# A change to a kernel

A Trainium2 kernel in Tile. Each change is traced through the code before it is run; then its result is given, and at the end why.

## The inputs

From the reference program:

~~~python
D_MODEL = 1024
BATCH = 1
SEQ = 256
DEPTH = 1
HEAD_DIM = 64
N_HEADS_FOX = 8
N_HEADS_DIL = 8
D_FOX = N_HEADS_FOX * HEAD_DIM
D_DIL = N_HEADS_DIL * HEAD_DIM
D_MIX = D_FOX + D_DIL
D_PROJ = 3 * D_FOX + 3 * D_DIL + N_HEADS_FOX
DIL_PATTERNS = ((128, 1), (512, 4), (2048, 16))
BLOCK = 128
ROPE_THETA = 10000.0
N_GROUPS = 4
EXPERTS_PER_GROUP = 8
N_EXPERTS = N_GROUPS * EXPERTS_PER_GROUP
TOP_K_INNER = 2
D_EXPERT = 512
EPS = 1e-6
NEG = -1e30
FORGET_BIAS_INIT = 3.0
CHUNK = 64
MIX_WIDTH = D_MODEL
LRU_WIDTH = MIX_WIDTH // 2
LRU_BLOCKS = 8
LRU_BLOCK = LRU_WIDTH // LRU_BLOCKS
CONV_WIDTH = 4
LRU_C = 8.0
ATT_WIDTH = MIX_WIDTH - LRU_WIDTH
ATT_HEADS = 8
ATT_HEAD_DIM = ATT_WIDTH // ATT_HEADS
LEFT_CHUNKS = 8
BAND_CHUNKS = LEFT_CHUNKS + 1
REL_CLIP = 128
MEM_LEN = 256
MEM_HEADS = 4
MEM_HEAD_DIM = D_MODEL // MEM_HEADS
PEER_HEADS = 8
N_KEYS = 128
N_EXPERTS_2 = N_KEYS * N_KEYS
PEER_TOPK = 16
PEER_KEY_DIM = 128
PEER_QUERY_DIM = 2 * PEER_KEY_DIM
PEER_BLOCK = 128
def setup_inputs(seed=0):
    out = dict(first_inputs(seed))
    for name, value in second_inputs(seed + 1).items():
        if name != "x":
            out[name + "_2"] = value
    return out
def setup_inputs(seed=0):
    import zlib
    import numpy as np
    out = dict(_drawn_inputs(seed))
    spreads = {}
    factors = {'q_norm_fox': 3.856,
     'k_norm_fox': 2.754,
     'k_norm_dil': 3.004,
     'b_router_group': 8.0,
     'b_router_expert': 4.252,
     'norm_mix_2': 2.795,
     'conv_b_2': 3.351,
     'gate_a_b_2': 8.0,
     'gate_x_b_2': 8.0,
     'norm_grp_a_2': 4.079,
     'norm_grp_b_2': 4.422,
     'norm_cross_2': 8.0,
     'norm_mem_2': 8.0,
     'norm_ffn_2': 23.165,
     'norm_final_2': 7.89}
    for name, (base, spread) in spreads.items():
        noise = np.random.default_rng([zlib.crc32(name.encode()), seed]).standard_normal(out[name].shape)
        drawn = base * np.exp(spread * noise) if base else spread * noise
        out[name] = __import__('jax').numpy.asarray(drawn.astype(out[name].dtype))
    for name, factor in factors.items():
        out[name] = (out[name] * factor).astype(out[name].dtype)
    return out
~~~

## The kernel

This version passes the check below. Parts that the changes do not touch are left out, as marked.

~~~python
from contextlib import ExitStack
import concourse.bass as bass
import concourse.tile as tile
from concourse import mybir
F32 = mybir.dt.float32
F32R = mybir.dt.float32r
BF = mybir.dt.bfloat16
F16 = mybir.dt.float16
I32 = mybir.dt.int32
U32 = mybir.dt.uint32
AF = mybir.ActivationFunctionType
OP = mybir.AluOpType
AX = mybir.AxisListType
PSUM = bass.MemoryType.PSUM
EPS = 1e-6
NEG = -1e30
CAP = 32
NSLOT = 3
NSLOT2 = 2
WL = 4
EXTRA = 4
EXTRA2 = 4
SPAN = (slice(0, 128), slice(128, 384))
def body(tc, A, out):
    nc = tc.nc
    pin = tc.keep_in_program_order
    V, S, G, T = nc.vector, nc.scalar, nc.gpsimd, nc.tensor
    es = ExitStack()
    pool = lambda **k: es.enter_context(tc.tile_pool(**k))
    keep = pool(name="keep", bufs=1)
    sm = pool(name="sm", bufs=3)
    weights = ExitStack()
    stream = weights.enter_context(tc.tile_pool(name="stream", bufs=NSLOT, side="right"))
    split = weights.enter_context(tc.tile_pool(name="split", bufs=4, side="right"))
    until = ExitStack()
    stream2 = until.enter_context(tc.tile_pool(name="stream2", bufs=NSLOT2, side="right"))
    psa = pool(name="psa", bufs=4, space=PSUM)
    banks = ExitStack()
    psb = banks.enter_context(tc.tile_pool(name="psb", bufs=4, space=PSUM))
    def bank(p="b", name=None):
        q = psa if p == "a" else psb
        return q.tile([128, 512], F32, name="ps" + p, tag="ps" + p)
    ring = [stream] * NSLOT + [stream2] * NSLOT2
    def new_slot(p=None):
        if p is None:
            p = ring.pop(0)
            if not hasattr(p, "tile"):
                return p
            ring.append(p)
        return p.tile([128, 2048], F32, name="slot", tag="slot")
    def keep_clock(n):
        ps = bank("b")
        for _ in range(n):
            pin(T.matmul(ps[:, 0:128], lhsT=onesq, rhs=onesq, start=True, stop=True))
    def half_slot(src, i, pieces=1):
        t = new_slot()
        n = 2048 // pieces
        for j in range(pieces):
            nc.sync.dma_start(out=t[:, j * n:(j + 1) * n], in_=src[i][:, j * n:(j + 1) * n])
        return t
    def slots(src):
        if isinstance(src, list):
            yield from src
            return
        for i in range(2):
            yield half_slot(src, i)
    x = keep.tile([128, 2, 1024], F32, name="x")
    col = keep.tile([128, A["col"].shape[1]], F32, name="col")
# ... lines 69 to 76 left out
    COL = {}
    at = 128
# ... lines 79 to 85 left out
    def new_parts():
        return [keep.tile([128, 8, 256], F32R, name=n, tag=n) for n in ("xh", "xl")]
    xh, xl = new_parts()
    onesq = keep.tile([128, 128], F32, name="onesq")
    G.memset(onesq, 1.0)
    R = keep.tile([128, 256], F32, name="R")
    sp8 = keep.tile([128, 4], F32, name="sp8")
    sm8 = keep.tile([128, 4], F32, name="sm8")
    def rsqrt(ms, scale, n):
        u = sm.tile([128, n], F32, tag="rs_u", name="rs_u")
        V.tensor_scalar(u, ms, scale, EPS, op0=OP.mult, op1=OP.add)
        y = sm.tile([128, n], F32, tag="rs_y", name="rs_y")
        S.activation(y, u, AF.Ln)
        S.activation(y, y, AF.Exp, scale=-0.5)
        a = sm.tile([128, n], F32, tag="rs_a", name="rs_a")
        V.tensor_tensor(a, y, y, op=OP.mult)
        V.tensor_tensor(a, a, u, op=OP.mult)
        V.tensor_scalar(a, a, -0.5, 1.5, op0=OP.mult, op1=OP.add)
        r = sm.tile([128, n], F32, tag="rs_r", name="rs_r")
        V.tensor_tensor(r, a, y, op=OP.mult)
        return r
    class InOrder:
        def __init__(self):
            self.last = None
        def __call__(self, ins):
            if self.last is not None:
                tc.add_manual_dep(ins.ins, self.last.ins.name, mybir.DependencyInfo(
                    mybir.DependencyClass.NoSync, mybir.DependencyReason.DATA), reason="in order")
            self.last = ins
            return ins
    class Steady:
        def __init__(self):
            self.order = InOrder()
        def __getattr__(self, name):
            return lambda *a, **k: self.order(getattr(V, name)(*a, **k))
    beside, beside2 = [], []
    def tick():
        for lane in (beside2, beside):
            while lane:
                try:
                    next(lane[0])
                    break
                except StopIteration:
                    lane.pop(0)
    def drain():
        while beside or beside2:
            tick()
    room = []
    def scratch(shape, dt, name):
        if room:
            p, bufs = room[-1]
            return p.tile(shape, dt, tag=name, name=name, bufs=bufs)
        return split.tile(shape, dt, tag="wh", name=name)
    class Norm:
        def __init__(self, gain, src=None):
            self.src = x if src is None else src
            self.gain = gain
            self.ss = sm.tile([128, 2, 2], F32, tag="ss", name="ss")
        def half(self, h, wait=0, p="b"):
            for _ in range(wait):
                yield
# ... lines 147 to 164 left out
        def whole(self):
            for h in range(2):
                for _ in self.half(h):
                    pass
        def factor(self):
            s = sm.tile([128, 2], F32, tag="ss1", name="ss1")
            V.tensor_tensor(s, self.ss[:, :, 0], self.ss[:, :, 1], op=OP.add)
            return rsqrt(s, 1.0 / 1024, 2)
    def hi_lo(src, hi, lo, sub, V=V):
        if sub in "VG":
            V.tensor_copy(hi, src)
        else:
            S.activation(hi, src, AF.Copy)
        (V if sub in "vV" else G).tensor_tensor(lo, src, hi, op=OP.subtract)
    def matmul3(ps, a, b, start, stop):
        T.matmul(ps, lhsT=a[0], rhs=b[0], start=start, stop=False)
        T.matmul(ps, lhsT=a[0], rhs=b[1], start=False, stop=False)
        T.matmul(ps, lhsT=a[1], rhs=b[0], start=False, stop=stop)
    def parts(w, i, sub, V=V):
        wh = split.tile([128, 512], F32R, tag="wh", name="wh")
        wl = split.tile([128, 512], F32R, tag="wl", name="wl", bufs=WL)
        hi_lo(w.rearrange("p (k n) -> p k n", k=4)[:, i], wh, wl, sub, V)
        return wh, wl
    def stream3(x2, w, k0, ps, start, stop, subs="vgvv", made=()):
        for i in range(4):
            tick()
            wh, wl = made[i] if i < len(made) else parts(w, i, subs[(k0 + i) % len(subs)])
            for t in range(2):
                tt = slice(t * 128, (t + 1) * 128)
                matmul3(ps[t], (x2[0][:, k0 + i, tt], x2[1][:, k0 + i, tt]), (wh, wl), start and i == 0, stop and i == 3)
    def proj3(x2, src, p="a", subs="vgvv"):
        ps = [bank(p), bank(p)]
        for h, w in enumerate(slots(src)):
            stream3(x2, w, 4 * h, ps, h == 0, h == 1, subs)
        return ps
    def projT(x2, src, evac, p="a", subs="vgvv", flush=False, later=False, V=V):
        s = list(slots(src))
        ps = [bank(p).rearrange("p (j n) -> p j n", j=2) for b in range(2)]
# ... lines 203 to 212 left out
        def take():
            for b in range(2):
                evac(b, ps[b])
            yield
# ... lines 217 to 221 left out
    def spread(r, f=None, out=None):
        d = split.tile([128, 2, 128], F32, tag="wh", name="diag")
        for t in range(2):
            V.tensor_scalar(d[:, t], ident, r[:, t:t + 1], 1.0 if f is None else f, op0=OP.mult, op1=OP.mult)
        for _ in range(2):
            yield
        ps = bank("b")
        for t in range(2):
            pin(T.matmul(ps[:, t * 128:(t + 1) * 128], lhsT=onesq, rhs=d[:, t], start=True, stop=True))
        V.tensor_copy(R if out is None else out, ps[:, 0:256])
    def across(R, parts=slice(None)):
        return R[parts, None, :].to_broadcast([128 if parts == slice(None) else 64, 2, 256])
    def attend(ap, pairs, qk, mask, v, evac, ready):
        def scores(pr):
            P = ap.tile([128, 2, 384], F32, tag="P", name="P")
            mx = sm.tile([128, 2, 2], F32, tag="mx", name="mx")
            l = sm.tile([128, 2, 2], F32, tag="l", name="l")
# ... lines 239 to 256 left out
        def values(pr, P):
            PT = ap.tile([128, 2, 2, 256], F32, tag="PT", name="PT")
# ... lines 259 to 273 left out
        PP = []
# ... lines 275 to 283 left out
    def group_out(o2, sq, gaincols, c, ps, sumsq):
        g = gaincols[:, c:c + 1]
        S.activation(o2[0][:, c, :], ps, AF.Copy, scale=g)
        V.scalar_tensor_tensor(o2[1][:, c, :], ps, g, o2[0][:, c, :], op0=OP.mult, op1=OP.subtract)
        if c % 4 == 0:
            S.activation(sumsq, ps, AF.Square)
        else:
            S.activation(sq, ps, AF.Square)
            G.tensor_tensor(sumsq, sumsq, sq, op=OP.add)
    def put_heads(pt, g, t, qz, kT):
        pv = pt.rearrange("p (j n) -> p j n", j=4)
        tt = slice(t * 128, (t + 1) * 128)
        if g == 0:
            S.activation(qz[0:64, 0, :, tt], pv[0:64], AF.Copy)
            V.tensor_copy(qz[64:128, 1, :, tt], pv[64:128])
        else:
            S.activation(kT[:, :, tt], pv, AF.Copy)
    def mix_part(o2, w, g, sumsq, norm, subs="vgvv", made=()):
        box = []
        def factor():
            for _ in range(2):
                yield
            pr = bank("b")
            for t in range(2):
                pin(T.matmul(pr[:, t:t + 1], lhsT=sumsq[:, t * 128:(t + 1) * 128], rhs=ones_c, start=True, stop=True))
            box.append(rsqrt(pr[:, 0:2], 1.0 / 512, 2))
# ... lines 310 to 320 left out
    def mixer1(norm1, norm2, tab2, wr, fox, done):
        with tc.tile_pool(name="m1o", bufs=1) as po:
            o2 = [po.tile([128, 8, 256], F32R, name=f"o2{i}") for i in range(2)]
            sumsq = [po.tile([128, 256], F32, name=f"sumsq{g}") for g in range(2)]
            rest = []
            heads1(norm1, norm2, tab2, wr, o2, sumsq, rest, fox)
            done()
            with tc.tile_pool(name="nrm1", bufs=2) as p:
                room.append((p, 2))
                mix_part(o2, rest, 1, sumsq[1], norm2)
                drain()
                room.pop()
    def heads1(norm1, norm2, tab2, wr, o2, sumsq, rest, fox):
        with ExitStack() as e:
            p1 = e.enter_context(tc.tile_pool(name="m1", bufs=1))
            p2 = e.enter_context(tc.tile_pool(name="m1w", bufs=2))
            tab = p1.tile([128, A["tab1"].shape[1]], F32, name="tab")
# ... lines 338 to 344 left out
            wf = [p1.tile([128, 8, 8], F32R, name=f"wf{i}") for i in range(2)]
            r = p1.tile([128, 2], F32, name="r")
            r2 = p1.tile([128, 2], F32, name="r2")
            def factors():
                V.tensor_copy(r, norm1.factor())
                V.tensor_tensor(r2, r, r, op=OP.mult)
                V.tensor_scalar(r2, r2, 1.0 / 64, None, op0=OP.mult)
                yield
            g8 = p1.tile([128, 4, 64], F32, name="g8")
            V.tensor_scalar(g8[:, 0::2], gains[:, 0::2], 0.125, None, op0=OP.mult)
            V.tensor_copy(g8[:, 1::2], gains[:, 1::2])
            cg = p1.tile([128, 2, 2, 2, 64], F32, name="cg")
            def softplus():
                lam = COL["lam"]
                l1, l2, l3 = [p1.tile([128, 4], F32, name=f"l{i}") for i in range(3)]
# ... lines 360 to 377 left out
            def router():
                for _ in range(4):
                    yield
                hi_lo(tab2[:, 32:320].rearrange("p (k n) -> p k n", k=8), wr[0], wr[1], "v")
            def rope_gains():
                for g in range(2):
                    for t in range(2):
                        yield
                        for h in range(2):
                            gg = g8[:, 2 + g, 32 * h:32 * h + 32]
                            G.tensor_tensor(cg[:, g, t, 0, 32 * h:32 * h + 32], gg, cos2[:, t], op=OP.mult)
                            G.tensor_tensor(cg[:, g, t, 1, 32 * h:32 * h + 32], gg, sin2[:, t], op=OP.mult)
            cq = p1.tile([128, 2, 2, 8, 2], F32, name="cq")
            G.memset(cq, 1.0)
            lf = p1.tile([128, 2, 8], F32, name="lf")
            def forget():
# ... lines 394 to 402 left out
                fT = split.tile([8, 256], F32, tag="wh", name="fT")
# ... lines 404 to 408 left out
                fx = sm.tile([128, 2, 8], F32, name="fx")
                for t in range(2):
                    V.scalar_tensor_tensor(fx[:, t], pst[:, 8 * t:8 * t + 8], r[:, t:t + 1], COL["b_forget"], op0=OP.mult, op1=OP.add)
                fa = sm.tile([128, 2, 8], F32, name="fa")
# ... lines 413 to 427 left out
            vv = p1.tile([128, 2, 2, 512], F32, name="vv")
            qaT = [new_slot(fox)[:66].rearrange("p (h n) -> p h n", h=8) for _ in range(2)]
            qz = p1.tile([128, 2, 4, 256], F32, name="qz")
            G.memset(qz[64:128, 0], 0.0)
            G.memset(qz[0:64, 1], 0.0)
            kT = p1.tile([128, 4, 256], F32, name="kT")
            def head_norm(ps, t):
                n = p2.tile([128, 8, 64], F32, tag="w1", name="hn")
                pv = ps.rearrange("p (h d) -> p h d", h=8)
                S.activation(n, pv, AF.Square)
                ss = sm.tile([128, 8], F32, tag="hss", name="hss")
                V.tensor_reduce(ss, n, axis=AX.X, op=OP.add)
                f = rsqrt(ss, r2[:, t:t + 1], 8)
                V.tensor_scalar(f, f, r[:, t:t + 1], None, op0=OP.mult)
                V.tensor_tensor(n, pv, f[:, :, None].to_broadcast([128, 8, 64]), op=OP.mult)
                return n
            def fox_qk(ps, g):
                qa = []
                for t in range(2):
                    n = head_norm(ps[t], t)
                    qa.append(p2.tile([128, 8, 66], F32, tag="w2", name="qa"))
# ... lines 449 to 463 left out
            def dil_qk(ps, g):
                rc = []
                for t in range(2):
                    n = head_norm(ps[t], t)
                    c = p2.tile([128, 8, 64], F32, tag="w2", name="rc")
# ... lines 469 to 484 left out
            def heads(g):
                if g == 0:
                    qk = lambda h: (qaT[0][:, h], qaT[1][:, h])
                else:
                    qk = lambda h: (qz[:, h % 2, h // 2], kT[:, h // 2])
                sq = p2.tile([128, 256], F32, tag="osq", name="osq", bufs=1)
                yield from attend(p2, [(2 * i, 2 * i + 1) for i in range(4)], qk, lambda h: (foxm, dilm)[g],
                              lambda h, kb: vv[:, g, kb, h * 64:h * 64 + 64],
                              lambda pr, ps: group_out(o2, sq, COL["out_norm"], 4 * g + pr[0] // 2, ps, sumsq[g]), ready[g])
                if g == 0:
                    ring[0:0] = [fox] * 2
# ... lines 496 to 523 left out
    def moe(norm, tab, wr, extra, norm2, more, after):
        nonlocal xh, xl
        with ExitStack() as e:
            p1 = e.enter_context(tc.tile_pool(name="moe", bufs=1))
            p2 = e.enter_context(tc.tile_pool(name="moew", bufs=2))
            iota = tab[:, 0:32]
            low = p1.tile([128, 4], F32, name="low")
            V.tensor_scalar(low, iota[:, 0:4], -64.0, None, op0=OP.add)
            triS = p1.tile([128, 128], BF, name="triS")
            onesb = p1.tile([128, 128], BF, name="onesb")
# ... lines 534 to 539 left out
            zT = split.tile([36, 256], F32, tag="wh", name="zT")
# ... lines 541 to 545 left out
            z = p1.tile([128, 2, 36], F32, name="z")
            for t in range(2):
                V.scalar_tensor_tensor(z[:, t], pz[:, 36 * t:36 * t + 36], r[:, t:t + 1], COL["b_router"], op0=OP.mult, op1=OP.add)
            xs = p1.tile([128, 2, 1024], F32, name="xs")
# ... lines 550 to 553 left out
            small = [a[:, 64 * i:64 * i + 64].rearrange("p (t n) -> p t n", t=2)
                     for a in (tab[:, 32:288], more.tile([128, 256], F32, name="small", tag="wr0", bufs=1)) for i in range(4)]
            mg = p1.tile([128, 2], F32, name="mg")
            V.tensor_reduce(mg, zg, axis=AX.X, op=OP.max)
            gi = p1.tile([128, 2, 4], F32, name="gi")
            for t in range(2):
                V.scalar_tensor_tensor(gi[:, t], zg[:, t], mg[:, t:t + 1], low, op0=OP.is_ge, op1=OP.mult)
            gm = p1.tile([128, 2], F32, name="gm")
# ... lines 562 to 567 left out
            dg = p1.tile([128, 2, 4], F32, name="dg")
            V.tensor_tensor(dg, zg, mg[:, :, None].to_broadcast([128, 2, 4]), op=OP.subtract)
            eg = p1.tile([128, 2, 4], F32, name="eg")
            S.activation(eg, dg, AF.Exp)
            pg = p1.tile([128, 2], F32, name="pg")
            V.tensor_reduce(pg, eg, axis=AX.X, op=OP.add)
            V.reciprocal(pg, pg)
            top = p1.tile([128, 2, 8], F32, name="top")
            tix = p1.tile([128, 2, 8], U32, name="tix")
# ... lines 577 to 579 left out
            tif = p1.tile([128, 2, 2], F32, name="tif")
# ... lines 581 to 586 left out
            Sb = p1.tile([128, 2, 32], BF, name="Sb")
# ... lines 588 to 599 left out
            def dispatch(q):
                e4 = slice(4 * q, 4 * q + 4)
                D = p2.tile([128, 2, 4, 32], F32, tag="D", name="D", bufs=1)
                V.tensor_tensor(D, iota[:, None, None, :].to_broadcast([128, 2, 4, 32]),
                                pm[:, :, e4, None].to_broadcast([128, 2, 4, 32]), op=OP.is_equal)
                return D
            D = dispatch(0)
            gt = p1.tile([128, 2, 2], F32, name="gt")
            d1 = p1.tile([128, 2], F32, name="d1")
            V.tensor_tensor(d1, top[:, :, 1], top[:, :, 0], op=OP.subtract)
            S.activation(d1, d1, AF.Exp)
            d2 = p1.tile([128, 2], F32, name="d2")
# ... lines 612 to 619 left out
            novi = p1.tile([1, 1], I32, name="novi")
            def past():
                ov = small[7]
                V.tensor_scalar(ov, ppv, float(CAP), None, op0=OP.is_ge)
                V.tensor_tensor(ov, ov, St, op=OP.mult)
                V.tensor_tensor(gov, ov, gw, op=OP.mult)
                ovs = p1.tile([128, 1], F32, name="ovs")
                V.tensor_reduce(ovs, ov.rearrange("p t n -> p (t n)"), axis=AX.X, op=OP.add)
                pov = bank("b")
                T.matmul(pov[:1, 0:1], lhsT=ovs, rhs=ones_c, start=True, stop=True)
                V.tensor_copy(novi, pov[:1, 0:1])
            ring.extend(keep.tile([128, 2048], F32, name="slot", tag=n) for n in ("xh", "xl"))
            for q in range(8):
# ... lines 633 to 638 left out
                if q:
                    D = dispatch(q)
                Dg = p2.tile([128, 2, 4, 32], F32, tag="Dg", name="Dg", bufs=1)
                G.tensor_tensor(Dg, D, gw[:, :, 4 * q:4 * q + 4, None].to_broadcast([128, 2, 4, 32]), op=OP.mult)
                xgT = p2.tile([128, 8, 128], F32, tag="xgT", name="xgT", bufs=1)
# ... lines 644 to 651 left out
                DgT = p2.tile([128, 2, 128], F32, tag="DgT", name="DgT", bufs=1)
# ... lines 653 to 666 left out
                hs = p2.tile([128, 512], F32, tag="hs", name="hs")
                S.activation(hs, pgu[0], AF.Silu)
                V.tensor_tensor(hs, hs, pgu[1], op=OP.mult)
                hT = p2.tile([128, 4, 128], F32, tag="hT", name="hT", bufs=1)
# ... lines 671 to 674 left out
                for h in range(2):
# ... lines 676 to 683 left out
                    ye = p2.tile([128, 512], F32, tag="hs", name="ye")
# ... lines 685 to 696 left out
    def overflow(p2, novi, gov, xs, norm, norm2, more):
        nov = nc.values_load(novi[0:1, 0:1], min_val=0, max_val=512)
        with tc.If(nov > 0):
            again = Norm(norm.gain, xs)
            again.whole()
            for ex in range(32):
# ... lines 703 to 715 left out
                for t in range(2):
                    hs = p2.tile([128, 512], F32, tag="hs", name="hs")
                    S.activation(hs, pg[t], AF.Silu)
                    V.tensor_tensor(hs, hs, pu[t], op=OP.mult)
                    hT = p2.tile([128, 4, 128], F32, tag="hT", name="hT", bufs=1)
# ... lines 721 to 732 left out
    def memory_kv(p1, p2, kT, vm):
# ... lines 734 to 737 left out
        rm = p1.tile([128, 2], F32, name="rm")
        V.tensor_copy(rm, n.factor())
        for _ in spread(rm):
            pass
        def chunk(c):
            if c < 2:
                projT((xh, xl), A["w_kv"][c], lambda b, ps:
                      V.tensor_tensor(kT[:, 4 * c + 2 * b:4 * c + 2 * b + 2], ps, across(R), op=OP.mult))
                return
            ps = proj3((xh, xl), A["w_kv"][c])
            for t in range(2):
                S.activation(vm[:, t, (c - 2) * 512:(c - 1) * 512], ps[t], AF.Copy, scale=rm[:, t:t + 1])
        return chunk
    def mixer2(norm1, norm2, ahead):
        with ExitStack() as e:
            p1 = e.enter_context(tc.tile_pool(name="m2", bufs=1))
            p2 = e.enter_context(tc.tile_pool(name="m2w", bufs=2))
            act = InOrder()
            bias = p1.tile([128, 8, 384], F32, name="bias")
            gaw = p1.tile([128, 2, 4, 128], F32, name="gaw")
            nc.sync.dma_start(out=gaw, in_=A["gates"].rearrange("p (g c n) -> p g c n", g=2, c=4))
            r2 = p1.tile([128, 2], F32, name="r2")
            R8 = p1.tile([128, 256], F32, name="R8")
            def factors():
                yield
                r = norm1.factor()
                V.tensor_copy(r2, r)
                yield from spread(r)
            xp = p1.tile([128, 4, 259], F32, name="xp")
            gT = p1.tile([128, 4, 256], F32, name="gT")
            qz = p1.tile([128, 2, 4, 256], F32, name="qz")
            def zeros():
                pin(V.memset(xp[:, :, 0:3], 0.0))
                yield
                pin(G.memset(qz[64:128, 0], 0.0))
                pin(G.memset(qz[0:64, 1], 0.0))
            kT = p1.tile([128, 4, 256], F32, name="kT")
            vv = p1.tile([128, 2, 512], F32, name="vv")
            o2 = [p1.tile([128, 8, 256], F32R, name=f"o2{i}") for i in range(2)]
            sumsq = [p1.tile([128, 256], F32, name=f"sumsq{g}") for g in range(2)]
            def lru():
                xc = p1.tile([128, 4, 256], F32, name="xc")
                ri = p1.tile([128, 2, 4, 256], F32, name="ri")
                rg, ig = ri[:, 0], ri[:, 1]
                th = p1.tile([128, 4, 256], F32, name="th")
                cw = COL["conv_w"].rearrange("p (c j) -> p c j", c=4)
                def gate(c):
                    ps = bank("b")
                    for g in range(2):
                        pin(T.matmul(ps[:, g * 256:(g + 1) * 256], lhsT=gaw[:, g, c, :], rhs=xc[:, c, :], start=True, stop=True))
                    act(S.activation(rg[:, c], ps[:, 0:256], AF.Sigmoid, bias=COL["ga_b"][:, c:c + 1]))
                    act(S.activation(ig[:, c], ps[:, 256:512], AF.Sigmoid, bias=COL["gx_b"][:, c:c + 1]))
# ... lines 790 to 818 left out
                for c in range(4):
                    V.tensor_tensor_scan(xc[:, c], rg[:, c], th[:, c], 0.0, op0=OP.mult, op1=OP.add)
                    ya = p2.tile([128, 256], F32, tag="ya", name="ya")
# ... lines 822 to 825 left out
            sq = p1.tile([128, 256], F32, name="osq")
# ... lines 827 to 830 left out
            def take(c, b, ps):
                bb = slice(2 * b, 2 * b + 2)
                if c == 0:
                    V.tensor_tensor(xp[:, bb, 3:259], ps, across(R), op=OP.mult)
                elif c == 1:
                    V.tensor_tensor(gT[:, bb], ps, across(R), op=OP.mult)
                elif c == 2:
                    for u in range(2):
                        half = slice(64 * u, 64 * u + 64)
                        V.tensor_tensor(qz[half, u, bb], ps[half], across(R8, half), op=OP.mult)
                else:
                    V.tensor_tensor(kT[:, bb], ps, across(R), op=OP.mult)
            M2 = ("vgvv", "gvgv", "gGVGVGVG", "VGVvgvvg")
            def preload():
                yield
                pin(S.preload_act_table_set("natural_log_exp_and_others"))
# ... lines 847 to 869 left out
    def cross(norm1, kT, vm, norm2):
        with ExitStack() as e:
            p1 = e.enter_context(tc.tile_pool(name="cr", bufs=1))
            p2 = e.enter_context(tc.tile_pool(name="crw", bufs=2))
            qT = p1.tile([128, 8, 256], F32, name="qT")
            o2 = [p1.tile([128, 8, 256], F32R, name=f"o2{i}") for i in range(2)]
            def head(h):
# ... lines 877 to 882 left out
                mx = sm.tile([128, 2], F32, tag="cmx", name="cmx")
                V.tensor_reduce(mx, pv, axis=AX.X, op=OP.max, negate=True)
                P = p2.tile([128, 2, 256], F32, tag="cP", name="cP")
                l = sm.tile([128, 2], F32, tag="cl", name="cl")
# ... lines 887 to 897 left out
                PT = p2.tile([128, 2, 256], F32, tag="cPT", name="cPT")
# ... lines 899 to 907 left out
            def factors():
                yield
                yield from spread(norm1.factor(), 0.0625)
# ... lines 911 to 916 left out
            for h in range(2):
# ... lines 918 to 922 left out
                for c in range(2):
                    stream3(o2, w[c], 4 * h, pp[c], h == 0, h == 1, made=() if c else made)
                    if h == 1:
                        for t in range(2):
                            V.tensor_tensor(x[:, t, c * 512:(c + 1) * 512], x[:, t, c * 512:(c + 1) * 512], pp[c][t], op=OP.add)
                        beside.append(norm2.half(c, 1))
    def peer(norm1):
        with ExitStack() as e:
            p1 = e.enter_context(tc.tile_pool(name="pe", bufs=1))
            act = p1.tile([128, 128, 256], F32, name="act")
            lend = [act[:, 64:96].rearrange("p a b -> p (a b)"), act[:, 96:128].rearrange("p a b -> p (a b)")]
            at = [0, 0]
            def tmp(n, r):
                at[r] += n
                assert at[r] <= 8192
                return lend[r][:, at[r] - n:at[r]]
            io128, io16 = COL["io128"], COL["io16"]
            ident16 = p1.tile([128, 128], F16, name="ident16")
            V.tensor_copy(ident16, ident)
            iop = p1.tile([128, 1], F32, name="iop")
            second = p1.tile([128, 2, 128], F16, name="second")
            first = p1.tile([128, 256], F32, name="first")
            gate = p1.tile([128, 256], F32, name="gate")
            rows = p1.tile([128, 256], U32, name="rows")
            e2 = ExitStack()
            p2 = e2.enter_context(tc.tile_pool(name="pew", bufs=1))
# ... lines 949 to 954 left out
            def factors():
                yield
                yield from spread(norm1.factor())
            beside.append(factors())
            for c in range(4):
                projT((xh, xl), A["w_query"][c], lambda b, ps, c=c:
                      V.tensor_tensor(qT[:, 4 * c + 2 * b:4 * c + 2 * b + 2], ps, across(R), op=OP.mult),
                      later=c == 0)
            room.pop()
            for k in range(0, 8, 2):
                xs = split.tile([128, 2, 256], F32, tag="wh", name="xs")
                V.tensor_tensor(xs, xh[:, k:k + 2], xl[:, k:k + 2], op=OP.add)
                V.tensor_tensor(xs, xs, across(R), op=OP.mult)
                hi_lo(xs, xh[:, k:k + 2], xl[:, k:k + 2], "v")
            eq = eqf.rearrange("p (h a b) -> p h a b", h=8, a=16)
# ... lines 970 to 979 left out
            s8 = p1.tile([128, 2, 8], F32, name="s8")
            steady = Steady()
            def top16(src, n, vals, idx):
                steady.max(vals[:, 0:8], src)
                yield n
                steady.max_index(idx[:, 0:8], vals[:, 0:8], src)
                yield n
                steady.match_replace(out=mr[:, 0:n], in_to_replace=vals[:, 0:8], in_values=src, imm_value=-3.0e38)
                yield n
                steady.max(vals[:, 8:16], mr[:, 0:n])
                yield n
                steady.max_index(idx[:, 8:16], vals[:, 8:16], mr[:, 0:n])
                yield n
            def scores():
                for t in range(2):
                    sc = scs[t].rearrange("p (j n) -> p j n", j=16)
                    for c in range(4):
                        ps = bank("b")
                        for j in range(4):
                            for u in range(2):
                                T.matmul(ps[64 * u:64 * u + 64, j * 128:(j + 1) * 128],
                                         lhsT=qT[:, 4 * c + j, t * 128 + 64 * u:t * 128 + 64 * u + 64],
                                         rhs=skT[:, (4 * c + j) * 128:(4 * c + j + 1) * 128], start=True, stop=True)
                        S.activation(sc[:, 4 * c:4 * c + 4], ps.rearrange("p (j n) -> p j n", j=4), AF.Copy)
            def choose():
                for t in range(2):
# ... lines 1006 to 1025 left out
                    for i in range(2):
                        for b in range(0, 8, 2):
# ... lines 1028 to 1030 left out
                            yield 512
                            steady.tensor_tensor(eq[:, hs], eq[:, hs], ih[:, hs, i, None, :].to_broadcast([128, 2, 16, 16]), op=OP.mult)
                            yield 512
                            steady.tensor_reduce(sel[t][:, i, hs], eq[:, hs], axis=AX.X, op=OP.add)
                            yield 512
                    steady.tensor_copy(second[:, t], sel[t][:, 1].rearrange("p h n -> p (h n)"))
                    steady.tensor_tensor(dd[:, t], t16, t16[:, :, 0:1].to_broadcast([128, 8, 16]), op=OP.subtract)
                for _ in range(3):
                    yield 1024
                pin(S.activation(dd, dd, AF.Exp))
                for _ in range(3):
                    yield 1024
                steady.tensor_reduce(s8, dd, axis=AX.X, op=OP.add)
                steady.reciprocal(s8, s8)
                steady.tensor_tensor(dd, dd, s8[:, :, :, None].to_broadcast([128, 2, 8, 16]), op=OP.mult)
                for _ in range(3):
                    yield 1024
                ps = [bank("b"), bank("b")]
                for t in range(2):
                    tt = slice(t * 128, (t + 1) * 128)
                    for i in range(2):
                        pin(T.transpose(ps[0][:, 256 * i + 128 * t:256 * i + 128 * t + 128], sel[t][:, i].rearrange("p h n -> p (h n)"), ident))
                    pin(T.transpose(ps[1][:, tt], dd[:, t].rearrange("p h n -> p (h n)"), ident))
                yield 1024
                steady.tensor_copy(first, ps[0][:, 0:256])
                steady.tensor_copy(gate, ps[1][:, 0:256])
                steady.tensor_scalar(fr, ps[0][:, 256:512], 2.0, None, op0=OP.mult)
                steady.scalar_tensor_tensor(fr, first, 128.0, fr, op0=OP.mult, op1=OP.add)
                steady.tensor_copy(bit, first)
                yield 1024
                steady.tensor_scalar(bit, bit, 1, None, op0=OP.bitwise_and)
                steady.tensor_copy(odd, bit)
                steady.scalar_tensor_tensor(rows, odd, -127.0, fr, op0=OP.mult, op1=OP.add)
            def paced(steps, most):
                n = 0
                for w in steps:
                    n += w + 58
                    while n >= most:
                        n -= most
                        yield
            def up(c, subs, V=V):
                projT((xh, xl), A["expert_u"][c], lambda b, ps:
                      S.activation(act[:, 4 * c + 2 * b:4 * c + 2 * b + 2], ps, AF.Copy), "a", subs, V=V)
            def tokens(s):
                return [128 * (s // 32) + 32 * j + s % 32 for j in range(4)]
            table = A["expert_v"].rearrange("c h p (two n) -> (c h p two) n", two=2)
            held, made = {}, {}
            def gather(s):
                held[s] = []
                for i, t in enumerate(tokens(s)):
                    if i % 2 == 0:
                        w = new_slot()
                    half = w[:, i % 2 * 1024:(i % 2 + 1) * 1024]
                    G.indirect_dma_start(out=half, out_offset=None, in_=table,
                                         in_offset=bass.IndirectOffsetOnAxis(ap=rows[:, t:t + 1], axis=0),
                                         bounds_check=16383, oob_is_err=False)
                    held[s].append(half)
            def pick(s):
                ts = tokens(s)
                pb = bank("b")
                for j, t in enumerate(ts):
                    T.matmul(pb[:, j * 128:(j + 1) * 128], lhsT=ident16[:, t % 128:t % 128 + 1].to_broadcast([128, 128]),
                             rhs=second[:, t // 128], start=True, stop=True)
                hot = p3.tile([128, 4, 128], F32, tag="hot", name="hot")
                V.tensor_scalar(hot, pb.rearrange("p (j n) -> p j n", j=4), iop, None, op0=OP.is_equal)
                pe = bank("b")
                for j, t in enumerate(ts):
                    T.matmul(pe[:, j * 128:(j + 1) * 128], lhsT=hot[:, j], rhs=act[:, :, t], start=True, stop=True)
                d = sm.tile([128, 4], F32, tag="d", name="d")
                for j, t in enumerate(ts):
                    one = pe[:, j * 128:(j + 1) * 128]
                    V.scalar_tensor_tensor(one, io128, first[:, t:t + 1], one, op0=OP.is_equal, op1=OP.mult, accum_out=d[:, j:j + 1])
                S.activation(d, d, AF.Gelu_apprx_tanh)
                z = Z[s % 3]
                V.tensor_tensor(z[:, :, 31], d, gate[:, ts[0]:ts[3] + 1:32], op=OP.mult)
                made[s] = z
            def add(s, py):
                z, m = made.pop(s), s % 32
                for h in range(2):
                    for j, v in enumerate(held[s]):
                        T.matmul(py[h][32 * j:32 * j + 32], lhsT=z[:, j, 31 - m:63 - m], rhs=v[:, h * 512:(h + 1) * 512],
                                 start=m == 0, stop=m == 31)
                del held[s]
            ss = p1.tile([128, 2, 2], F32, name="ssf")
            def finish(t, h, ps):
                half = slice(512 * h, 512 * h + 512)
                xc = x[:, t, half]
                V.tensor_tensor(xc, ps, xc, op=OP.add)
                junk = p3.tile([128, 512], BF, tag="hot", name="junk")
                S.activation(junk, xc, AF.Square, accum_out=ss[:, t, h:h + 1])
                V.tensor_tensor(xc, xc, nf[:, half], op=OP.mult)
                if h == 1:
                    s1 = sm.tile([128, 1], F32, tag="ssf1", name="ssf1")
                    V.tensor_tensor(s1, ss[:, t, 0:1], ss[:, t, 1:2], op=OP.add)
                    r = rsqrt(s1, 1.0 / 1024, 1)
                    S.activation(x[:, t, 0:512], x[:, t, 0:512], AF.Copy, scale=r)
                    V.tensor_scalar(x[:, t, 512:1024], x[:, t, 512:1024], r, None, op0=OP.mult)
                    for o in (slice(0, 512), slice(512, 1024)):
                        nc.sync.dma_start(out=out[t * 128:(t + 1) * 128, o], in_=x[:, t, o])
            jk = split.tile([128, 128], F32, tag="wh", name="jk")
            V.scalar_tensor_tensor(jk, ident, 1.0, io128, op0=OP.mult, op1=OP.mult, accum_out=iop)
            scores()
            beside.append(paced(choose(), 620))
            for c in range(32):
                if c == 24:
                    drain()
                up(c, "gv" if c < 20 else "vgvv", steady if c < 20 else V)
            weights.close()
            e2.close()
            ring[:] = [e.enter_context(tc.tile_pool(name="rows", bufs=4, side="right", reuse_waits="tile"))] * 4
            ring.extend(keep.tile([128, 2048], F32, name="slot", tag=n) for n in ("xh", "xl"))
            p3 = e.enter_context(tc.tile_pool(name="pick", bufs=2, reuse_waits="tile"))
            nf = e.enter_context(tc.tile_pool(name="gain", bufs=1, side="right", reuse_waits="tile")).tile([128, 1024], F32, name="nf")
            nc.sync.dma_start(out=nf, in_=A["norm_final"])
            Z = [p3.tile([128, 4, 64], F32, name=f"Z{i}", bufs=1) for i in range(3)]
            for z in Z:
                V.memset(z, 0.0)
            AHEAD = 2
            for s in range(AHEAD):
                gather(s)
                pick(s)
            for s in range(64):
                if s + AHEAD < 64:
                    gather(s + AHEAD)
                    pick(s + AHEAD)
                if s % 32 == 0:
                    py = [bank("a") for h in range(2)]
                add(s, py)
                if s % 32 == 31:
                    for h in range(2):
                        finish(s // 32, h, py[h])
    S.preload_act_table_set("natural_log_exp_and_others")
    norms = [Norm(COL[n]) for n in ("norm_mix", "norm_ffn", "norm_mix_2", "norm_cross", "norm_ffn_2")]
    with ExitStack() as e:
        with tc.tile_pool(name="more", bufs=EXTRA, side="right") as more, tc.tile_pool(name="fox", bufs=2, side="right") as fox:
            ring.extend([more] * EXTRA)
            tab2 = more.tile([128, A["tab2"].shape[1]], F32, name="tab2", bufs=1)
            wr = [more.tile([128, 8, 36], F32R, name=f"wr{i}", tag=f"wr{i}", bufs=1) for i in range(2)]
            late = ExitStack()
            def done():
                ring.extend([late.enter_context(tc.tile_pool(name="more2", bufs=EXTRA2, side="right"))] * EXTRA2)
            def after():
                ring[:] = [p for p in ring if p is stream or p is stream2]
                return [list(slots(A["w_in_2"][c])) for c in range(1)]
            mixer1(norms[0], norms[1], tab2, wr, fox, done)
            pm = e.enter_context(tc.tile_pool(name="memkv", bufs=1))
            kT = pm.tile([128, 8, 256], F32, name="kTm")
            vm = pm.tile([128, 2, 1024], F32, name="vm")
            ring.extend([kT.rearrange("p a b -> p (a b)"), vm.rearrange("p a b -> p (a b)")])
            ahead = moe(norms[1], tab2, wr, lambda p1, p2: memory_kv(p1, p2, kT, vm), norms[2], more, after)
            late.close()
        room.append((e.enter_context(tc.tile_pool(name="nrm2", bufs=2)), 2))
        mixer2(norms[2], norms[3], ahead)
        cross(norms[3], kT, vm, norms[4])
        room.pop()
    until.close()
    ring[:] = [stream] * NSLOT
    peer(norms[4])
    banks.close()
    es.close()
def layout(inputs):
    import numpy as np
    f = lambda n: np.asarray(inputs[n])
    A = {}
    def halves(a):
        return a.reshape(*a.shape[:-1], 2, 2048).swapaxes(-2, -3)
    def pack(w):
        k, n = w.shape
        return halves(w.reshape(k // 128, 128, n // 512, 512).transpose(2, 1, 0, 3).reshape(n // 512, 128, -1))
    def cols(v, n):
        return v.reshape(n, 128).T
    def rep(v):
        return np.broadcast_to(v.reshape(1, -1), (128, v.size))
    A["x"] = f("x")[0]
    bd = f("conv_w_2")[0]
# ... lines 1206 to 1214 left out
        np.ones((128, 1), np.float32), rep(np.arange(128, dtype=np.float32)), rep(np.arange(16, dtype=np.float32))], axis=1)
# ... lines 1216 to 1239 left out
        A[n] = halves(f(n)[0].reshape(8, 4, 4, 2, 128, 512).transpose(0, 2, 4, 3, 1, 5).reshape(8, 4, 128, 4096))
# ... lines 1241 to 1263 left out
def kernel(**inputs):
    import concourse.bacc as bacc
    from concourse.bass_utils import run_bass_kernel_spmd
    nc = bacc.Bacc("TRN2", target_bir_lowering=False, num_devices=1)
    arrays = layout(inputs)
    aps = {n: nc.dram_tensor(f"in_{n}_dram", a.shape, mybir.dt.from_np(a.dtype), kind="ExternalInput").ap()
           for n, a in arrays.items()}
    out = nc.dram_tensor("out_0_dram", (256, 1024), F32, kind="ExternalOutput").ap()
    with tile.TileContext(nc) as tc:
        body(tc, aps, out)
    r = run_bass_kernel_spmd(nc, [{f"in_{n}_dram": a for n, a in arrays.items()}], core_ids=[0])
    return r.results[0]["out_0_dram"].reshape(1, 256, 1024)
~~~

## The check

Each version is built for the chip and then run in the instruction-level simulator with its race detector on. The run must end, and the outputs must be finite and agree with the reference within bounds. A version can fail by a data race, a semaphore race, a deadlock, NaN or inf, wrong values, a read of memory that it has not written, or a refusal by the build. The simulator fills memory that was never written with NaN and refuses most reads of bytes that still belong to an earlier tile. Tile gives a tile its slot at its first write; tiles of one tag take their slots in the order in which the code first writes them, while other ready work may be reordered; a deadlock over slots is found when the kernel is built. The race detector takes semaphore waits and drains, with what follows from them, as order. Queue order serves between TensorE's matmuls and transposes, except in the row-tile case below; on another engine it does not order a compute instruction's write after an earlier compute instruction's read, whatever the distance. It also counts as data races, when nothing orders them, two engines on one PSUM bank and 32-partition quadrant, reads included; two matmuls from different row tiles of one tiling mode into one bank and quadrant; and two Pool instructions in which different Q7 cores both read or both write the same 16 partitions, the cores being counted from each operand's start partition. A wait on an engine's compute instruction covers its earlier compute instructions. Most reads of SBUF or PSUM bytes last written under another tensor's name are refused, padding included.

## Change 1, to the kernel above

~~~diff
--- before.py
+++ after.py
@@ -965,7 +965,8 @@
                 xs = split.tile([128, 2, 256], F32, tag="wh", name="xs")
                 V.tensor_tensor(xs, xh[:, k:k + 2], xl[:, k:k + 2], op=OP.add)
                 V.tensor_tensor(xs, xs, across(R), op=OP.mult)
-                hi_lo(xs, xh[:, k:k + 2], xl[:, k:k + 2], "v")
+                order = [a[:, k:k + 2].rearrange("p k (t g j) -> p (k t) j g", t=2, j=4) for a in (xh, xl)]
+                hi_lo(xs.rearrange("p k (t j g) -> p (k t) j g", t=2, j=4), *order, "v")
             eq = eqf.rearrange("p (h a b) -> p h a b", h=8, a=16)
             mr = eqf[:, 512:768]
             v16 = tmp(256, 1).rearrange("p (j n) -> p j n", j=16)
@@ -1074,45 +1075,60 @@
             def tokens(s):
                 return [128 * (s // 32) + 32 * j + s % 32 for j in range(4)]
             table = A["expert_v"].rearrange("c h p (two n) -> (c h p two) n", two=2)
-            held, made = {}, {}
+            held, bits, ones, ds, cols = {}, {}, {}, {}, {}
             def gather(s):
                 held[s] = []
-                for i, t in enumerate(tokens(s)):
-                    if i % 2 == 0:
-                        w = new_slot()
-                    half = w[:, i % 2 * 1024:(i % 2 + 1) * 1024]
-                    G.indirect_dma_start(out=half, out_offset=None, in_=table,
+                for t in tokens(s):
+                    w = new_row()
+                    G.indirect_dma_start(out=w, out_offset=None, in_=table,
                                          in_offset=bass.IndirectOffsetOnAxis(ap=rows[:, t:t + 1], axis=0),
                                          bounds_check=16383, oob_is_err=False)
-                    held[s].append(half)
+                    held[s].append(w)
+            def prepare(s):
+                pb = bank("b")
+                for j, t in enumerate(tokens(s)):
+                    pin(T.matmul(pb[:, j * 128:(j + 1) * 128], lhsT=ident16[:, t % 128:t % 128 + 1].to_broadcast([128, 128]),
+                                 rhs=second[:, t // 128], start=True, stop=True))
+                a = act[:, :, 4 * s:4 * s + 4]
+                part = p3.tile([128, 3, 128, 4], BF, tag="part", name="part")
+                rest = p3.tile([128, 128, 4], F32, tag="rest", name="rest", bufs=1)
+                hot = p3.tile([128, 4, 128], BF, tag="hot", name="hot")
+                pin(S.activation(part[:, 0], a, AF.Copy))
+                pin(V.tensor_scalar(hot, pb.rearrange("p (j n) -> p j n", j=4), iop, None, op0=OP.is_equal))
+                pin(V.tensor_tensor(rest, a, part[:, 0], op=OP.subtract))
+                pin(S.activation(part[:, 1], rest, AF.Copy))
+                bits[s] = hot, part, rest
+            def leave(s):
+                hot, part, rest = bits[s]
+                pin(V.tensor_tensor(part[:, 2], rest, part[:, 1], op=OP.subtract))
             def pick(s):
+                hot, part, _ = bits.pop(s)
+                pe = bank("b")
+                for j in range(4):
+                    for i in range(3):
+                        pin(T.matmul(pe[:, j * 128:(j + 1) * 128], lhsT=hot[:, j], rhs=part[:, i, :, j], start=i == 0, stop=i == 2))
+                ones[s] = pe
+            def select(s):
+                pe = ones.pop(s)
+                d = sm.tile([128, 4], F32, tag="d", name="d")
+                for j, t in enumerate(tokens(s)):
+                    one = pe[:, j * 128:(j + 1) * 128]
+                    pin(V.scalar_tensor_tensor(one, io128, first[:, t:t + 1], one, op0=OP.is_equal, op1=OP.mult, accum_out=d[:, j:j + 1]))
+                pin(S.activation(d, d, AF.Gelu_apprx_tanh))
+                ds[s] = d
+            def weigh(s):
                 ts = tokens(s)
-                pb = bank("b")
-                for j, t in enumerate(ts):
-                    T.matmul(pb[:, j * 128:(j + 1) * 128], lhsT=ident16[:, t % 128:t % 128 + 1].to_broadcast([128, 128]),
-                             rhs=second[:, t // 128], start=True, stop=True)
-                hot = p3.tile([128, 4, 128], F32, tag="hot", name="hot")
-                V.tensor_scalar(hot, pb.rearrange("p (j n) -> p j n", j=4), iop, None, op0=OP.is_equal)
-                pe = bank("b")
-                for j, t in enumerate(ts):
-                    T.matmul(pe[:, j * 128:(j + 1) * 128], lhsT=hot[:, j], rhs=act[:, :, t], start=True, stop=True)
-                d = sm.tile([128, 4], F32, tag="d", name="d")
-                for j, t in enumerate(ts):
-                    one = pe[:, j * 128:(j + 1) * 128]
-                    V.scalar_tensor_tensor(one, io128, first[:, t:t + 1], one, op0=OP.is_equal, op1=OP.mult, accum_out=d[:, j:j + 1])
-                S.activation(d, d, AF.Gelu_apprx_tanh)
-                z = Z[s % 3]
-                V.tensor_tensor(z[:, :, 31], d, gate[:, ts[0]:ts[3] + 1:32], op=OP.mult)
-                made[s] = z
+                cols[s] = Z[s % len(Z)]
+                pin(V.tensor_tensor(cols[s][:, :, 31], ds.pop(s), gate[:, ts[0]:ts[3] + 1:32], op=OP.mult))
             def add(s, py):
-                z, m = made.pop(s), s % 32
+                z, m = cols.pop(s), s % 32
                 for h in range(2):
                     for j, v in enumerate(held[s]):
-                        T.matmul(py[h][32 * j:32 * j + 32], lhsT=z[:, j, 31 - m:63 - m], rhs=v[:, h * 512:(h + 1) * 512],
-                                 start=m == 0, stop=m == 31)
+                        pin(T.matmul(py[h][32 * j:32 * j + 32], lhsT=z[:, j, 31 - m:63 - m], rhs=v[:, h * 512:(h + 1) * 512],
+                                     start=m == 0, stop=m == 31))
                 del held[s]
             ss = p1.tile([128, 2, 2], F32, name="ssf")
-            def finish(t, h, ps):
+            def finish(t, h, ps, nf):
                 half = slice(512 * h, 512 * h + 512)
                 xc = x[:, t, half]
                 V.tensor_tensor(xc, ps, xc, op=OP.add)
@@ -1137,28 +1153,32 @@
                 up(c, "gv" if c < 20 else "vgvv", steady if c < 20 else V)
             weights.close()
             e2.close()
-            ring[:] = [e.enter_context(tc.tile_pool(name="rows", bufs=4, side="right", reuse_waits="tile"))] * 4
-            ring.extend(keep.tile([128, 2048], F32, name="slot", tag=n) for n in ("xh", "xl"))
             p3 = e.enter_context(tc.tile_pool(name="pick", bufs=2, reuse_waits="tile"))
-            nf = e.enter_context(tc.tile_pool(name="gain", bufs=1, side="right", reuse_waits="tile")).tile([128, 1024], F32, name="nf")
-            nc.sync.dma_start(out=nf, in_=A["norm_final"])
-            Z = [p3.tile([128, 4, 64], F32, name=f"Z{i}", bufs=1) for i in range(3)]
+            rowp = e.enter_context(tc.tile_pool(name="rows", bufs=8, side="right", reuse_waits="tile"))
+            rest_of = [keep.tile([128, 2, 1024], F32, name="slot", tag=n)[:, i] for n in ("xh", "xl") for i in range(2)]
+            def new_row():
+                turn.append(turn.pop(0))
+                return rowp.tile([128, 1024], F32, tag="row", name="row") if turn[-1] is None else turn[-1]
+            turn = [None] * 8 + rest_of
+            Z = [p3.tile([128, 4, 64], F32, name=f"Z{i}", bufs=1) for i in range(4)]
             for z in Z:
                 V.memset(z, 0.0)
-            AHEAD = 2
-            for s in range(AHEAD):
-                gather(s)
-                pick(s)
-            for s in range(64):
-                if s + AHEAD < 64:
-                    gather(s + AHEAD)
-                    pick(s + AHEAD)
+            steps = ((gather, 2), (prepare, 3), (pick, 2), (leave, 3), (select, 2), (weigh, 1))
+            nf = None
+            for s in range(-3, 64):
+                for f, ahead in steps:
+                    if 0 <= s + ahead < 64 and (s + ahead) >= 0:
+                        f(s + ahead)
+                if s < 0:
+                    continue
                 if s % 32 == 0:
                     py = [bank("a") for h in range(2)]
                 add(s, py)
                 if s % 32 == 31:
+                    nf = rowp.tile([128, 1024], F32, tag="row", name="row")
+                    nc.sync.dma_start(out=nf, in_=A["norm_final"])
                     for h in range(2):
-                        finish(s // 32, h, py[h])
+                        finish(s // 32, h, py[h], nf)
     S.preload_act_table_set("natural_log_exp_and_others")
     norms = [Norm(COL[n]) for n in ("norm_mix", "norm_ffn", "norm_mix_2", "norm_cross", "norm_ffn_2")]
     with ExitStack() as e:
~~~

### Trace

1. The diff in order.
 - `hi_lo` of `xs` now writes `xh`/`xl` through permuted views.
 - `held, made` become `held, bits, ones, ds, cols`.
 - `gather` takes one `new_row()` of [128, 1024] per token.
 - `pick` is split into `prepare`, `leave`, `pick`, `select` and `weigh`, with tags `part`, `rest`, `hot` and `d`.
 - `add` reads `cols`, and its matmuls are pinned.
 - `finish` takes `nf`.
 - Pools: `pick`, then `rows` with 8 bufs. `rest_of` comes from `keep` tags `xh` and `xl`. There are four Z tiles, and `nf` is taken from tag `row`.
 - The loop runs from -3 to 63 over `steps`.

2. Do the permuted columns match their reader? The source `"p k (t j g) -> p (k t) j g"` names token 128t+32j+g. The destination `"p k (t g j) -> p (k t) j g"` puts it at column 128t+4g+j. With s = 32t+g that is 4s+j. `tokens(s)[j]` is 128(s//32)+32j+s%32, the same token. For s=0 the tokens are 0, 32, 64, 96 at columns 0..3; for s=33, j=2 token 193 is at 134; for s=63 the tokens 159, 191, 223, 255 are at 252..255. `act[:, :, 4 * s:4 * s + 4]` agrees. In the destination k steps 256 and t steps 128, so (k t) merges into count 4, step 128. Both operands are [128, 4, 4, 32].

3. Does another reader of `xh` expect the old order? The `w_query` projections are written before this loop, and `across(R)` multiplies `xs` before the permutation. After it only `up` reads the pair among the printed lines, and `act` keeps the column order. Parts of projT and choose are left out; nothing printed in them names the pair's token order. Closed on the printed lines.

4. `prepare`: `pb` holds four 128-column results, one whole bank. `part[:, 0]` is bf16 of `act`, `rest` is fp32, `part[:, 1]` is bf16 of `rest`, and `leave` writes `part[:, 2]`. Is it written before `pick` reads it? Iteration s calls gather(s+2), prepare(s+3), pick(s+2), leave(s+3), select(s+2), weigh(s+1). At s=-3: prepare(0), leave(0). At s=-2: gather(0), prepare(1), pick(0), leave(1), select(0). At s=-1: gather(1), prepare(2), pick(1), leave(2), select(1), weigh(0). At s=0, add(0). pick(k) always follows leave(k) by an iteration, so all three parts are written. At s=61, prepare and leave are out of range and pick(63) runs; at s=62, weigh(63) runs. The dictionaries match.

5. Slots of `part` and `hot`, two each: prepare(s+3) is written while s+2 is still unread by pick, and s+1 was read in the previous iteration. Two suffice. `rest` has one buffer: leave(s+2) precedes prepare(s+3) in code and does not need it. No cycle there. `junk` shares tag `hot`; 512 bf16 is 1024 bytes, equal to `hot`.

6. Operands of `pick`: `hot` and `part` are both bf16, K=128, N=128, rhs step 4 elements. Each 128-column group goes start, middle, stop before the next group starts in that bank. By the Trainium skill's PSUM page a start clears bits, not data, so finished columns survive. The one-hot is exact, and three bf16 pieces retain about 24 bits. `select` reads one PSUM tensor, `one`, besides SBUF `io128`. Fine.

7. Z: `weigh(s+1)` writes Z[(s+1)%4] while add(s) is next. Z[0] is reused at step 4 after add(0) has read it. So weigh(k+4) waits for add(k), which comes earlier in code. Fine by itself, and it gives a chain add(k) -> weigh(k+4) -> add(k+4).

8. Space: `rows` is 8×4096 = 32768, where before it was 4×8192 plus 4096 for `gain`. `pick` is now part 2×3072, rest 2048, hot 2×1024, Z 4×1024 = 14336, where before it was 4096+3072 = 7168. Net growth is 3072 bytes. Against that, `e2` and `weights` have closed. The total needs the widths of `col` and the `sm` tiles, which are not all printed, so it cannot be formed.

9. `new_row`: `turn` has 8 Nones followed by four `rest_of` entries. It rotates one per token, so gather number n (n = 4s+j) uses turn n%12. Numbers 0..7 get `row` tiles; 8, 9, 10, 11 get rest_of[0..3]; number 20 gets rest_of[0] again. Three steps of four rows are live at gather(s+2): 12, which the twelve entries would cover.

10. What are the four entries? `[keep.tile([128, 2, 1024], F32, name="slot", tag=n)[:, i] for n in ("xh", "xl") for i in range(2)]` evaluates its element expression for every (n, i). That is four `tile()` calls: two separate tiles under tag `xh`, two under `xl`, and `keep` has `bufs=1`. rest_of[0] is half 0 of tile X1 and rest_of[1] is half 1 of a different tile X2, both needing the single `xh` slot. The halves are not two views of one tile.

11. When is the slot freed for X2? X1 is first written by gather number 8 (s=2, j=0) and then at 20, 32, ... , 248, since 8+12·20 = 248, which is s=62, j=0. Its release depends on all accessors, so it comes after add(62). X2 is first written by number 9 (s=2, j=1), and add(2) reads it as `held[2][1]`.

12. Could the scheduler escape by running X1's later users ahead? add(62) needs weigh(62), which rewrites Z[2]. That waits for add(58), and by step 7 back through 54, 50, ..., 6 to add(2). add(2), j=1, reads `z` and X2's data, and weigh(6) must wait for that read. The pinned matmuls also put add(2) before add(62) on TensorE. So the gather into X2 waits for X1's release, that release waits for add(62), add(62) waits for add(2), and add(2) waits for the gather into X2. The cycle closes with no alternative order. The `xl` pair repeats it: numbers 10 and 11, with 10's tile last written at 250, also s=62.

13. Could X1 be released early and reused, giving a stale read instead? The stated release covers every accessor traced for that tile, and numbers 20 onward access the same X1 object through `turn`. No early release follows from the code.

14. Remaining: `nf` takes a `row` slot at s=31 and 63. At s=31, step 31's rows have been read by add(31), so one comes free. `finish` reads it after the DMA. It adds no cycle of its own.

15. Weighing: the permutation, split precision and pipeline hold. Space is uncertain but grows by little. The slot cycle over tag `xh` is certain on every schedule and is met when slots are allotted, before any simulation. The forecast is a deadlock found by the build.

Verdict before the run: it deadlocks (chance of passing: 4 in 100).

### Result

The version deadlocked.

~~~text
DeadlockException: Deadlock detected!
Tile slot_18718 (needed by I-18844, InstDMACopy from kernel.py::1083) is waiting for a slot of tag 'xh' of pool 'keep' (bufs=1); all of that tag's slots are held by slot_18717.
Tile slot_18720 (needed by I-18850, InstDMACopy from kernel.py::1083) is waiting for a slot of tag 'xl' of pool 'keep' (bufs=1); all of that tag's slots are held by slot_18719.
Tile row_19061 (needed by I-19064, InstDMACopy from kernel.py::1083) is waiting for a slot of tag 'row' (without tag= or offset=, a tile's tag is its name) of pool 'rows' (bufs=8); all of that tag's slots are held by row_18894, row_18898, row_18902, row_18906, row_18951, row_18955, row_18959, row_18963.
If the tiles on a line above must be live at the same time, raise bufs= for their tag or give some of them another tag.
  line 1292, in kernel: with tile.TileContext(nc) as tc:
~~~

## Trying a fix

Steps 10 to 12 found it: in `rest_of`, slot_18718 waits on slot_18717 for tag `xh`, and slot_18720 on slot_18719 for `xl`. The wait for row_19061 on eight held rows follows from those. Each tag needs one tile whose two halves are both listed.

~~~diff
--- before.py
+++ after.py
@@ -1156,5 +1156,6 @@
             p3 = e.enter_context(tc.tile_pool(name="pick", bufs=2, reuse_waits="tile"))
             rowp = e.enter_context(tc.tile_pool(name="rows", bufs=8, side="right", reuse_waits="tile"))
-            rest_of = [keep.tile([128, 2, 1024], F32, name="slot", tag=n)[:, i] for n in ("xh", "xl") for i in range(2)]
+            rest_tiles = [keep.tile([128, 2, 1024], F32, name="slot", tag=n) for n in ("xh", "xl")]
+            rest_of = [r[:, i] for r in rest_tiles for i in range(2)]
             def new_row():
                 turn.append(turn.pop(0))
~~~

One tile now holds each `keep` slot, and twelve distinct places cover the three steps of four rows that are live. No bytes are added. At step 31 `nf` takes a place that `add(31)` frees; `gather(34)` can wait for `finish`, which needs nothing later. `junk` likewise finds a free `hot` slot. What remains is a race or wrong values that the build error hid, neither of which the printed lines show. Chance of passing: 85 in 100.

The patched version passed the check.

The pass confirms that one tile per tag ends the wait and that no second fault lay behind it in the simulator; the patched version was not run on a chip. The patch cures the fault for the check. It gives up no part of the change, keeps all twelve row places and adds no order. The printed lines show no other place with this slip.

## Why change 1 failed

The deciding rule is that tiles of one tag share its `bufs` slots and that a tile's release waits for all its accessors; the message confirms the sharing. Before the change, `ring.extend(...)` called `keep.tile` once per tag, and `gather` sliced each tile into halves afterwards, so no tag needed a second slot.

On a chip. The build stops while the instructions are being ordered, so no program exists and nothing reaches a chip.

The trace in hindsight. Steps 10 to 12 decided it, and they hold: the message bears out both pairs, and the pass of the patched version confirms that they were the whole fault. Step 9's count of twelve live rows holds too, since `gather(s+2)` is issued before `add(s)`. Step 3 rested partly on left-out lines of `projT` and `choose`, and step 8 could form no space total. The patched version keeps the permutation, the bf16 split, the order of steps and the pools, so its pass settles those doubts for the simulator.

To carry over. When a change moves a `tile()` call into a comprehension or loop that also runs over slices, count the calls per tag against `bufs`, and find the last use of each tile that stays in a rotation.
